# A change to a kernel

A Trainium2 kernel in Tile for eight cores. Each change is traced through the code before it is run; then its result is given, and at the end why.

## The inputs

From the reference program:

~~~python
D_MODEL = 1024
BATCH = 1
SEQ = 512
DEPTH = 1
CHUNK = 64
N_META = 16
D_CONV = D_MODEL // 4
CONV_WIDTH = 31
N_Q_HEADS = 8
N_KV_HEADS = 2
HEAD_DIM = 64
D_ATTN = N_Q_HEADS * HEAD_DIM
D_KV = N_KV_HEADS * HEAD_DIM
WINDOW = 128
N_PREV_CHUNKS = WINDOW // CHUNK - 1
N_HGRN_HEADS = 4
HGRN_DIM = 64
D_HGRN = N_HGRN_HEADS * HGRN_DIM
D_MIX = D_CONV + D_ATTN + D_HGRN
IN_SPLITS = (2 * D_CONV, D_ATTN, D_KV, D_KV, D_HGRN, D_HGRN, D_HGRN, D_HGRN)
D_IN_PROJ = 2 * D_CONV + D_ATTN + 2 * D_KV + 4 * D_HGRN
N_GROUPS = 4
EXPERTS_PER_GROUP = 8
N_EXPERTS = N_GROUPS * EXPERTS_PER_GROUP
TOP_K = 2
D_EXPERT = D_MODEL // 4
EPS = 1e-6
kernel_name = "hymba_chunked_conv_swa_hgrn2_hmoe"
_drawn_inputs = setup_float32
def setup_float32(seed: int = 0) -> dict:
    key = jax.random.key(0)
    ks = jax.random.split(key, 24)
    def n(k, shape, scale):
        return scale * jax.random.normal(k, shape, jnp.float32)
    return {
        "x": n(ks[0], (BATCH, SEQ, D_MODEL), 1.0),
        "meta_tokens": n(ks[1], (N_META, D_MODEL), 1.0),
        "mix_norm": 1.0 + n(ks[2], (DEPTH, D_MODEL), 0.02),
        "w_in": n(ks[3], (DEPTH, D_MODEL, D_IN_PROJ), D_MODEL ** -0.5),
        "conv_dw_w": n(ks[4], (DEPTH, CONV_WIDTH, D_CONV), CONV_WIDTH ** -0.5),
        "conv_dw_b": n(ks[5], (DEPTH, D_CONV), 0.02),
        "conv_ln_g": 1.0 + n(ks[6], (DEPTH, D_CONV), 0.02),
        "conv_ln_b": n(ks[7], (DEPTH, D_CONV), 0.02),
        "attn_sinks": n(ks[8], (DEPTH, N_Q_HEADS), 0.5),
        "hgrn_lb_logits": n(ks[9], (DEPTH, D_HGRN), 0.5),
        "hgrn_norm_g": 1.0 + n(ks[10], (DEPTH, D_HGRN), 0.02),
        "w_out": n(ks[11], (DEPTH, D_MIX, D_MODEL), D_MIX ** -0.5),
        "ffn_norm": 1.0 + n(ks[12], (DEPTH, D_MODEL), 0.02),
        "w_router_group": n(ks[13], (DEPTH, D_MODEL, N_GROUPS), D_MODEL ** -0.5),
        "b_router_group": n(ks[14], (DEPTH, N_GROUPS), 0.01),
        "w_router_expert": n(ks[15], (DEPTH, D_MODEL, N_EXPERTS), D_MODEL ** -0.5),
        "b_router_expert": n(ks[16], (DEPTH, N_EXPERTS), 0.01),
        "w_exp_gate": n(ks[17], (DEPTH, N_EXPERTS, D_MODEL, D_EXPERT), D_MODEL ** -0.5),
        "w_exp_up": n(ks[18], (DEPTH, N_EXPERTS, D_MODEL, D_EXPERT), D_MODEL ** -0.5),
        "w_exp_down": n(ks[19], (DEPTH, N_EXPERTS, D_EXPERT, D_MODEL), D_EXPERT ** -0.5),
        "final_norm": 1.0 + n(ks[20], (D_MODEL,), 0.02),
    }
def setup_float32(seed=0):
    import zlib
    import numpy as np
    out = dict(_drawn_inputs(seed))
    spreads = {}
    factors = {'conv_ln_g': 9.369,
     'conv_ln_b': 3.949,
     'attn_sinks': 15.319,
     'hgrn_norm_g': 11.845,
     'b_router_group': 11.442,
     'b_router_expert': 12.745,
     'final_norm': 8.67,
     'ffn_norm': 2.673}
    for name, (base, spread) in spreads.items():
        noise = np.random.default_rng([zlib.crc32(name.encode()), seed]).standard_normal(out[name].shape)
        drawn = base * np.exp(spread * noise) if base else spread * noise
        out[name] = __import__('jax').numpy.asarray(drawn.astype(out[name].dtype))
    for name, factor in factors.items():
        out[name] = (out[name] * factor).astype(out[name].dtype)
    return out
def setup_inputs():
    return {k: jnp.asarray(v).astype(jnp.bfloat16) for k, v in setup_float32(0).items()}
~~~

## The kernel

This version passes the check below. Parts that the changes do not touch are left out, as marked.

~~~python
import numpy as np
import ml_dtypes
import concourse.tile as tile
import concourse.bass as bass
from concourse import mybir
BF = mybir.dt.bfloat16
F32 = mybir.dt.float32
F16 = mybir.dt.float16
I32 = mybir.dt.int32
U8 = mybir.dt.uint8
ALU = mybir.AluOpType
AF = mybir.ActivationFunctionType
AX = mybir.AxisListType
G8 = [list(range(8))]
EPS = 1e-6
C = 96
DBG = None
def input_shard_spec():
    return {}
def _consts():
    bf = ml_dtypes.bfloat16
    r = np.arange(128)
    ident = np.eye(128)
    iota1 = np.tile(np.arange(1, C + 1)[None], (128, 1))
    lt = (r[:, None] < r[None, :])
    i4 = np.tile(np.eye(32), (4, 1))
    pq = (r[:, None] % 32 == r[None, :] % 32)
    sa = np.zeros((128, 2, 32))
    for a in range(2):
        for k in range(128):
            sa[k, a, 16 * a + k % 16] = 1
    cb = np.concatenate([ident, lt, pq, i4, iota1, sa.reshape(128, 64)], axis=1).astype(bf)
    dist = np.full((128, 4, 208), 1.0e9, np.float32)
    for j in range(4):
        for rr in range(128):
# ... lines 36 to 39 left out
            ok = (kk >= 0) & ((kc == qc) | (kc == qc - 1))
            dist[rr, j, :192] = np.where(ok, np.abs(qpos - (16 + kk)), 1.0e9)
            dist[rr, j, 192:] = np.abs(qpos - np.arange(16))
    masks = np.zeros((128, 6, 128), np.uint8)
    for li, m in enumerate((0, 1, 2, 4, 8, 16)):
        for s in range(32):
            for t in range(32):
                if m == 0:
                    v = s == t
                else:
                    v = (s // (2 * m) == t // (2 * m)) and (s % (2 * m) < m) and (t % (2 * m) >= m)
                if v:
                    for i in range(4):
                        masks[32 * i + s, li, t::32] = 1
    return cb, dist.reshape(128, 832), masks.reshape(128, 768)
def kernel(tc, ins, outs):
    nc = tc.nc
    cb_np, dist_np, mask_np = _consts()
    cb_d = nc.inline_tensor(cb_np, name="cb_const")
    dist_d = nc.inline_tensor(dist_np, name="dist_const")
    mask_d = nc.inline_tensor(mask_np, name="mask_const")
    eye_d = nc.inline_tensor(np.eye(8, dtype=np.float32), name="eye_const")
    slope_d = nc.inline_tensor(np.array([[-8.0 * 2.0 ** -(i + 1)] for i in range(8)], np.float32), name="slope_const")
    V, S, P, T = nc.vector, nc.scalar, nc.gpsimd, nc.tensor
    def dbg(name, ap):
        if DBG is not None:
            DBG(nc, name, ap)
    with tc.sbuf_pool(name="sb", bufs=1) as sb, tc.psum_pool(name="ps", bufs=1) as pp:
        shared = {"X": "s1", "fin_": "s1", "xTb": "s1", "part": "s2", "whi": "s2", "XgT": "s3", "xt": "s3", "Yg": "s4", "wt": "s4", "Z0": "s5", "wlo": "s5",
                  "tg": "s6", "dist": "s6", "sgl": "s7", "sm": "s7", "jk": "s9", "sqj": "s9"}
        def st(shape, dt, name):
            return sb.tile(shape, dt, name=name, tag=shared.get(name, name))
        def pb(name, n=512, dt=F32):
            return pp.tile([128, n], dt, name=name, tag="b", bufs=4)
        def ph(name):
            return pp.tile([128, 2, 512], F32, name=name, tag="h", bufs=2)
        pid = nc.sync.partition_id()
        oth = pid + 1 - 2 * (pid % 2)
        half = pid // 2
        quad = pid // 4
        D_ = nc.sync.dma_start
        xt = st([128, 5, 1024], BF, "xt")
        x = ins["x"]
        for a in range(4):
            S.dma_start(out=xt[:, a, :], in_=x[0, a * 128:(a + 1) * 128, :])
        S.dma_start(out=xt[0:16, 4, :], in_=ins["meta_tokens"][:, :])
        NCB = 128 * 3 + 32 + C + 64
        cb = st([128, NCB], BF, "cb")
        D_(out=cb[:], in_=cb_d[:, :])
        ident, lt, pqb, i4 = cb[:, 0:128], cb[:, 128:256], cb[:, 256:384], cb[:, 384:416]
        iota1 = cb[:, 416:416 + C]
        sa = cb[:, 416 + C:480 + C].rearrange("p (a t) -> p a t", a=2)
        gm8 = st([8, 128], BF, "gm8")
        D_(out=gm8[:], in_=ins["mix_norm"][0, :].rearrange("(k p) -> k p", p=128))
# ... lines 94 to 97 left out
        def ldw(col0, n, start):
            D_(out=wt[:, :, col0:col0 + n], in_=w_in[0, :, bass.ds(start, n)].rearrange("(k p) c -> p k c", p=128))
# ... lines 100 to 115 left out
        D_(out=masks[:], in_=mask_d[:, :].rearrange("p (l t) -> p l t", l=6))
        dist = st([128, 4, 208], F32, "dist")
        D_(out=dist[:], in_=dist_d[:, :].rearrange("p (j t) -> p j t", j=4))
        oh8 = st([128, 8], F32, "oh8")
        D_(out=oh8[:], in_=eye_d[bass.ds(pid, 1), :].to_broadcast([128, 8]))
        slope = st([128, 1], F32, "slope")
        D_(out=slope[:], in_=slope_d[bass.ds(pid, 1), :].to_broadcast([128, 1]))
        sink_b = st([128, 1], BF, "sink_b")
        D_(out=sink_b[:], in_=ins["attn_sinks"][0:1, bass.ds(pid, 1)].to_broadcast([128, 1]))
        ngb = st([128, 32], BF, "ngb")
        D_(out=ngb[:], in_=ins["hgrn_norm_g"][0:1, bass.ds(pid * 32, 32)].to_broadcast([128, 32]))
        cvb = st([64, 3, 256], BF, "cvb")
        D_(out=cvb[:, 0, :], in_=ins["conv_dw_b"][0:1, :].to_broadcast([64, 256]))
        D_(out=cvb[:, 1, :], in_=ins["conv_ln_g"][0:1, :].to_broadcast([64, 256]))
        D_(out=cvb[:, 2, :], in_=ins["conv_ln_b"][0:1, :].to_broadcast([64, 256]))
        wo = st([128, 8, 1024], BF, "wo")
        w_out = ins["w_out"]
        D_(out=wo[:, 0:2, :], in_=w_out[0, 0:256, :].rearrange("(k p) n -> p k n", p=128))
        for r in range(8):
            D_(out=wo[16 * r:16 * r + 16, 2:6, :], in_=w_out[0, 256 + 64 * r:320 + 64 * r, :].rearrange("(c p) n -> p c n", p=16))
        for r in range(8):
            D_(out=wo[16 * r:16 * r + 16, 6:8, :], in_=w_out[0, 768 + 32 * r:800 + 32 * r, :].rearrange("(c p) n -> p c n", p=16))
        wgu = st([128, 4, 8, 512], BF, "wgu")
        wdn = st([128, 4, 2, 1024], BF, "wdn")
        def load_expert(g, after=None):
            if after is not None:
                P.tensor_copy(wgu[0:1, g, 0, 0:1], after)
                P.tensor_copy(wgu[0:1, g, 0, 256:257], after)
                P.tensor_copy(wdn[0:1, g, 0, 0:1], after)
            D_(out=wgu[:, g, :, 0:256], in_=ins["w_exp_gate"][0, bass.ds(pid + 8 * g, 1), :, :].rearrange("e (k p) f -> p (e k) f", p=128))
            D_(out=wgu[:, g, :, 256:512], in_=ins["w_exp_up"][0, bass.ds(pid + 8 * g, 1), :, :].rearrange("e (k p) f -> p (e k) f", p=128))
            D_(out=wdn[:, g], in_=ins["w_exp_down"][0, bass.ds(pid + 8 * g, 1), :, :].rearrange("e (k p) f -> p (e k) f", p=128))
        load_expert(0)
        x_own = st([128, 2, 256], BF, "x_own")
# ... lines 150 to 154 left out
        for q in range(4):
            cs = slice(256 * q, 256 * q + 256)
            for a2 in range(2):
                D_(out=x_own[32 * q + 16 * a2:32 * q + 16 * a2 + 16, :, :], in_=x[0].rearrange("(j a r) f -> a r j f", j=2, a=2)[a2, bass.ds(pid * 16, 16), :, cs])
            D_(out=gffn[32 * q:32 * q + 32, :], in_=ins["ffn_norm"][0:1, cs].to_broadcast([32, 256]))
            D_(out=gfin[32 * q:32 * q + 32, :], in_=ins["final_norm"][cs].rearrange("(o d) -> o d", o=1).to_broadcast([32, 256]))
        rb_b = st([64, 36], BF, "rb_b")
        D_(out=rb_b[:, 0:4], in_=ins["b_router_group"][0:1, :].to_broadcast([64, 4]))
        D_(out=rb_b[:, 4:36], in_=ins["b_router_expert"][0:1, :].to_broadcast([64, 32]))
        load_expert(1)
        ones_b = st([128, 128], BF, "ones_b")
        V.memset(ones_b[:], 1.0)
        negh = st([128, 5], F32, "negh")
        V.memset(negh[:], -0.5)
# ... lines 169 to 171 left out
        V.memset(warm[:], 0.0)
        wps = ph("wps")
        for i in range(9):
            T.matmul(wps[:, 0, :], ones_b[:], warm[:], start=True, stop=True)
        ATh = st([128, 4, 128], BF, "ATh")
        ATl = st([128, 4, 128], BF, "ATl")
        P.memset(ATh[:], 0.0)
        P.memset(ATl[:], 0.0)
        D = st([128, 4, 32], F32, "D")
# ... lines 181 to 197 left out
        identh = st([128, 128], F16, "identh")
        V.tensor_copy(identh[:], ident)
        identf = st([128, 128], F32, "identf")
        V.tensor_copy(identf[:], ident)
        pqf = st([128, 128], F32, "pqf")
        P.tensor_copy(pqf[:], pqb)
        xTb = st([128, 8, 528], BF, "xTb")
        gmp = pb("gmp", 8, BF)
        T.transpose(gmp[:, 0:8], gm8[:], ident[0:8, 0:8])
        gmix = st([128, 8], F32, "gmix")
        V.tensor_copy(gmix[:], gmp[:, 0:8])
        sqj = st([128, 1024], BF, "sqj")
        for a in (0, 1, 2, 3, 4):
            M = 128 if a < 4 else 16
            c0 = 16 + 128 * a if a < 4 else 0
            xp = pb("xp", 1024, BF)
            for k in range(8):
                T.transpose(xp[:, k * M:(k + 1) * M], xt[0:M, a, k * 128:(k + 1) * 128], ident[0:M, 0:M])
            V.tensor_copy(xTb[:, :, c0:c0 + M], xp[:, 0:8 * M].rearrange("p (k t) -> p k t", k=8))
            S.activation(sqj[0:M], xt[0:M, a, :], AF.Square, accum_out=ss[0:M, a:a + 1])
        whi = st([128, 8, 480], F16, "whi")
        wlo = st([128, 8, 288], F16, "wlo")
        def scale_w(c0, c1, l1, eng):
            for k in range(8):
                if eng is V:
                    V.tensor_scalar(whi[:, k, c0:c1], wt[:, k, c0:c1], gmix[:, k:k + 1], None, ALU.mult)
                else:
                    S.activation(whi[:, k, c0:c1], wt[:, k, c0:c1], AF.Copy, scale=gmix[:, k:k + 1])
            for k in range(8):
                V.scalar_tensor_tensor(wlo[:, k, c0:l1], wt[:, k, c0:l1], gmix[:, k:k + 1], whi[:, k, c0:l1], ALU.mult, ALU.subtract)
        scale_w(0, 128, 128, V)
        scale_w(128, 480, 288, S)
        P.tensor_scalar(ss[:], ss[:], 1.0 / 1024, EPS, ALU.mult, ALU.add)
        rst = st([128, 5], F32, "rst")
        P.tensor_tensor(rst[:], ss[:], negh[:], ALU.pow)
        rsth = st([128, 5], F32, "rsth")
        P.tensor_scalar(rsth[:], rst[:], 0.5, None, ALU.mult)
        rsp = ph("rsp")
        for (b, c0, a, n) in ((0, 0, 4, 16), (0, 16, 0, 128), (0, 144, 1, 128), (1, 0, 2, 128), (1, 128, 3, 128)):
            T.matmul(rsp[:, b, c0:c0 + n], rst[:, a:a + 1].to_broadcast([128, 128]), identf[:, 0:n], start=True, stop=True)
        rsH = st([128, 272], F32, "rsH")
        S.activation(rsH[0:64, :], rsp[0:64, 0, 0:272], AF.Copy, scale=0.5)
# ... lines 240 to 296 left out
        def small_level(li, kt, qt):
            pl = ph("pl")
            for H in range(2):
                hs = slice(64 * H, 64 * H + 64)
                for b2 in range(2):
                    for i in range(4):
                        c = b2 * 128 + i * 32
                        T.matmul(pl[32 * i:32 * i + 32, H, b2 * 32:b2 * 32 + 32], kt[hs, c:c + 32], qt[hs, c:c + 32], start=True, stop=True, tile_position=(64 * H, 32 * i))
            return lambda: V.copy_predicated(D[:].rearrange("p (h b) t -> p h (b t)", h=2), masks[:, li, :].rearrange("p (h t) -> p h t", h=2), pl[:, :, 0:64])
        def split(hi_, lo_, src):
            S.copy(hi_, src)
            V.tensor_sub(lo_, src, hi_)
# ... lines 309 to 315 left out
        Q, K = Qs[0][:], kk[:, 16:272]
        m, li = 1, 0
        while m <= 128:
# ... lines 319 to 322 left out
                    def diag():
                        for i in range(4):
                            bl = slice(32 * i, 32 * i + 32)
                            S.copy(ATh[bl, :, bl], D[bl, :, :])
                            P.tensor_sub(ATl[bl, :, bl], D[bl, :, :], ATh[bl, :, bl])
# ... lines 328 to 342 left out
                def store(m=m, pl=pl):
                    if m == 32:
                        for i in (0, 2):
                            r_, c_ = slice(32 * i, 32 * i + 32), slice(32 * i + 32, 32 * i + 64)
                            split(ATh[r_, :, c_].rearrange("p (h b) t -> p h b t", h=2), ATl[r_, :, c_].rearrange("p (h b) t -> p h b t", h=2),
                                  pl[r_, :, 0:64].rearrange("p h (b t) -> p h b t", b=2))
                    elif m == 64:
                        split(ATh[0:64, :, 64:128].rearrange("p (h b) t -> p h b t", h=2), ATl[0:64, :, 64:128].rearrange("p (h b) t -> p h b t", h=2),
                              pl[0:64, :, 0:128].rearrange("p h (b t) -> p h b t", b=2))
                    else:
                        split(E128[0][:], E128[1][:], pl[:, :, 0:128])
# ... lines 354 to 356 left out
            def vw(ap):
                return ap.rearrange("p (n h m) -> p n h m", h=2, m=m)
# ... lines 359 to 363 left out
            Q, K = Qn, Kn
# ... lines 365 to 403 left out
        for H in range(2):
# ... lines 405 to 410 left out
            for j in range(4):
                cp = (V.tensor_copy, V.tensor_copy, P.tensor_copy, S.copy)[j]
                d0 = (14 if H == 0 else 286) - j
                cp(Hs[32 * j:32 * j + 32, :, d0:d0 + 272 - c0], chl[rows, :, c0:])
        sk = st([128, 1], F32, "sk")
        V.tensor_copy(sk[:], sink_b[:])
        sink8 = st([128, 1], F32, "sink8")
        V.tensor_scalar(sink8[:], sk[:], 8.0, None, ALU.mult)
        S.activation(dist[:], dist[:], AF.Copy, scale=slope[:])
        pA = pb("pA")
        pAm = pb("pAm", 64)
# ... lines 422 to 426 left out
        ka = st([64, 528], F16, "ka")
        S.copy(qa[:], pA[0:64, :])
        V.tensor_mul(ka[:, 0:512], pA[64:128, :], rsF[64:128, 16:528])
        V.tensor_mul(ka[:, 512:528], pAm[64:128, 0:16], rsF[64:128, 0:16])
        gg = st([128, 4, 32], F32, "gg")
        ug = st([128, 4, 32], F32, "ug")
        for a in (4, 0, 1, 2, 3):
            pv = pb("pv")
            M = 128 if a < 4 else 16
            c0 = 16 + a * 128 if a < 4 else 0
            for k in range(8):
                lv = xTb[:, k, c0:c0 + M]
                T.matmul(pv[0:M, 0:160], lv, whi[:, k, 192:352], start=(k == 0), stop=(k == 7), skip_group_check=True)
                if k < 7:
                    T.matmul(pv[0:M, 0:96], lv, wlo[:, k, 192:288], start=False, stop=False, skip_group_check=True)
                if k == 6:
                    T.matmul(pv[0:M, 0:96], xTb[:, 7, c0:c0 + M], wlo[:, 7, 192:288], start=False, stop=False, skip_group_check=True)
            S.activation(ivh[0:M, a, :], pv[0:M, 0:64], AF.Copy, scale=rst[0:M, a:a + 1])
            V.scalar_tensor_tensor(ivl[0:M, a, :], pv[0:M, 0:64], rst[0:M, a:a + 1], ivh[0:M, a, :], ALU.mult, ALU.subtract)
            S.activation(vb[0:M, a, :], pv[0:M, 96:160], AF.Copy, scale=rst[0:M, a:a + 1])
            if a < 4:
                S.activation(ug[:, a, :], pv[:, 64:96], AF.Copy, scale=rsth[:, a:a + 1])
        S.activation(gg[:], ug[:], AF.Tanh)
        V.scalar_tensor_tensor(gg[:], gg[:], 1.0, ug[:], ALU.add, ALU.mult)
        V.tensor_tensor(gg[:], gg[:], ngb[:].unsqueeze(1).to_broadcast([128, 4, 32]), ALU.mult)
        sm = st([128, 4, 208], F32, "sm")
        for j in range(4):
            sp = pb("sp", 208)
            lo_k = 0 if j == 0 else 128 * j - 64
            c0 = 64 if j == 0 else 0
            if j == 0:
                T.matmul(sp[:, 0:64], qa[:, 0:128], ka[:, 0:64], start=True, stop=True)
            T.matmul(sp[:, c0:192], qa[:, j * 128:(j + 1) * 128], ka[:, lo_k:128 * j + 128], start=True, stop=True)
            T.matmul(sp[:, 192:208], qa[:, j * 128:(j + 1) * 128], ka[:, 512:528], start=True, stop=True)
            V.scalar_tensor_tensor(sm[:, j, :], sp[:, 0:208], rst[:, j:j + 1], dist[:, j, :], ALU.mult, ALU.add)
        mx = st([128, 4], F32, "mx")
        V.tensor_reduce(mx[:], sm[:], AX.X, ALU.max)
        V.tensor_scalar(mx[:], mx[:], sink8[:], -0.125, ALU.max, ALU.mult)
        pr = st([128, 4, 208], F16, "pr")
        den = st([128, 4], F32, "den")
        for j in range(4):
            S.activation(pr[:, j, :], sm[:, j, :], AF.Exp, bias=mx[:, j:j + 1], scale=0.125, accum_out=den[:, j:j + 1])
        esk = st([128, 4], F32, "esk")
        S.activation(esk[:], mx[:], AF.Exp, bias=sk[:])
# ... lines 471 to 473 left out
        for j in range(4):
            if j < 2:
                V.tensor_scalar(pr[:, j, :], pr[:, j, :], rden[:, j:j + 1], None, ALU.mult)
            else:
                S.activation(pr[:, j, :], pr[:, j, :], AF.Copy, scale=rden[:, j:j + 1])
        pcv = pb("pcv")
        for b in range(4):
            i = 0
            for h in range(2):
                for m in range(8):
                    lv = Hs[:, h, 4 * m + 128 * b:4 * m + 128 * b + 128]
                    T.matmul(pcv[:, b * 32:b * 32 + 32], lv, cwd[:, m, :], start=(i == 0), stop=(i == 15))
                    i += 1
        csend = st([128, 4, 32], F32, "csend")
        S.copy(csend[:].rearrange("p b c -> p (b c)"), pcv[:, 0:128])
        inc_c = cc.remote_dma_broadcast_einops(crecv[:], csend[:], remote_sem=cc.sems[0], rearrange="R (S p) b c -> S (b p) R c", sizes=dict(b=4))
        oh = pb("oh")
# ... lines 491 to 493 left out
            def three(h_, l_, c_):
                ops.extend([(h_, ivh[:, c_, :]), (h_, ivl[:, c_, :]), (l_, ivh[:, c_, :])])
# ... lines 496 to 506 left out
        hr = st([128, 4], F32, "hr")
        V.tensor_reduce(hr[:], osq[:].rearrange("p (b e) -> p b e", b=4), AX.X, ALU.add)
        V.tensor_scalar(hr[:], hr[:], 1.0 / 64, EPS, ALU.mult, ALU.add)
        P.tensor_tensor(hr[:], hr[:], negh[:, 0:4], ALU.pow)
        V.tensor_tensor(gg[:], gg[:], hr[:].unsqueeze(2).to_broadcast([128, 4, 32]), ALU.mult)
        yh = st([128, 4, 32], F32, "yh")
        V.tensor_tensor(yh[:], gg[:], oh[:, 0:256].rearrange("p (b e) -> p b e", b=4)[:, :, 0:32], ALU.mult)
        dbg("yh", yh[:].rearrange("p b e -> p (b e)"))
        yb = st([128, 4, 2, 32], BF, "yb")
        S.copy(yb[:, :, 0, :], yh[:])
        V.tensor_sub(yb[:, :, 1, :], yh[:], yb[:, :, 0, :])
        pyt = pb("pyt", 512, BF)
        for tb in range(4):
            T.transpose(pyt[0:64, tb * 128:(tb + 1) * 128], yb[:, tb].rearrange("p h e -> p (h e)"), ident)
        hsend = st([64, 512], BF, "hsend")
        V.tensor_copy(hsend[:].rearrange("c (s b p) -> c b s p", s=8, b=4), pyt[0:64, :].rearrange("c (b s p) -> c b s p", b=4, s=8))
        inc_h = cc.remote_dma_broadcast_einops(Yh[:], hsend[:], remote_sem=cc.sems[2], rearrange="R (c p) (S t) -> S (R p) c t", sizes=dict(c=4, t=64))
        cc.wait_inc(cc.sems[0], inc_c, acquire=[crecv[:]])
        cvf = st([64, 3, 256], F32, "cvf")
        S.copy(cvf[:, 0, :], cvb[:, 0, :])
        S.activation(cvf[:, 1:3, :], cvb[:, 1:3, :], AF.Copy, scale=0.5)
        z = st([64, 256], F32, "z")
        V.tensor_add(z[:], crecv[:].rearrange("p r c -> p (r c)"), cvf[:, 0, :])
# ... lines 530 to 533 left out
        rv = st([64, 1], F32, "rv")
        V.tensor_scalar(rv[:], mv[:, 1:2], EPS, None, ALU.add)
        P.tensor_tensor(rv[:], rv[:], negh[0:64, 0:1], ALU.pow)
        V.tensor_scalar(z[:], z[:], mv[:, 0:1], rv[:], ALU.subtract, ALU.mult)
        V.tensor_mul(z[:], z[:], cvf[:, 1, :])
        V.tensor_add(z[:], z[:], cvf[:, 2, :])
        ez = st([64, 256], F32, "ez")
        S.activation(ez[:], z[:], AF.Tanh)
        V.scalar_tensor_tensor(z[:], ez[:], 1.0, z[:], ALU.add, ALU.mult)
        zb = st([64, 2, 256], BF, "zb")
        S.copy(zb[:, 0, :], z[:])
        V.tensor_sub(zb[:, 1, :], z[:], zb[:, 0, :])
        pct = pb("pct", 256, BF)
        for h_ in range(2):
            for k in range(2):
                T.transpose(pct[:, (h_ * 2 + k) * 64:(h_ * 2 + k + 1) * 64], zb[:, h_, k * 128:(k + 1) * 128], ident[0:64, 0:64])
        Yc = st([128, 4, 64], BF, "Yc")
        V.tensor_copy(Yc[:].rearrange("p c t -> p (c t)"), pct[:])
# ... lines 552 to 555 left out
        pT2 = pb("pT2", 512, F16)
        pTs = st([128, 512], F16, "pTs")
        for j in range(4):
            T.transpose(pT[:, j * 128:(j + 1) * 128], pr[:, j, 64:192], identh)
            if j > 0:
                T.transpose(pT2[64:128, j * 128:(j + 1) * 128], pr[:, j, 0:64], identh, tile_position=(0, 64))
            T.transpose(pT2[0:16, j * 128:(j + 1) * 128], pr[:, j, 192:208], identh, tile_position=(0, 0))
        S.copy(pTs[:], pT[:])
        V.tensor_copy(pTp[64:128, 128:512], pT2[64:128, 128:512])
        V.tensor_copy(pTm[0:16, :], pT2[0:16, :])
        asend = st([64, 512], F16, "asend")
        po = pb("po")
        for j in range(4):
            sl = slice(j * 128, (j + 1) * 128)
            T.matmul(po[0:64, sl], vb[:, j, :], pTs[:, sl], start=True, stop=False)
            if j > 0:
                T.matmul(po[0:64, sl], vb[:, j - 1, :], pTp[:, sl], start=False, stop=False)
            T.matmul(po[0:64, sl], vb[:, 4, :], pTm[:, sl], start=False, stop=True)
        S.copy(asend[:].rearrange("c (s b p) -> c b s p", s=8, b=4), po[0:64, :].rearrange("c (b s p) -> c b s p", b=4, s=8))
        dbg("asend", asend[:])
        inc_a = cc.remote_dma_broadcast_einops(Ya[:], asend[:], remote_sem=cc.sems[1], rearrange="R (c p) (S t) -> S (R p) c t", sizes=dict(c=4, t=64))
        cc.wait_inc(cc.sems[1], inc_a, acquire=[Ya[:]])
        cc.wait_inc(cc.sems[2], inc_h, acquire=[Yh[:]])
        mixers.__exit__(None, None, None)
        load_expert(2, Yh[0:1, 0, 0:1])
        gfp = pb("gfp", 8, BF)
        T.transpose(gfp[:, 0:8], gf8[:], ident[0:8, 0:8])
        gfc = st([128, 8], F32, "gfc")
        V.tensor_copy(gfc[:], gfp[:, 0:8])
        wrh = st([128, 8, 36], BF, "wrh")
        wrf = st([128, 8, 36], F32, "wrf")
        wrl = st([128, 8, 36], BF, "wrl")
        V.tensor_tensor(wrf[:], wr[:], gfc[:].unsqueeze(2).to_broadcast([128, 8, 36]), ALU.mult)
        V.tensor_copy(wrh[:], wrf[:])
        V.tensor_sub(wrl[:], wrf[:], wrh[:])
        pw = pb("pw")
        kts = [(Yh[:, 0], 6), (Yh[:, 1], 7), (Yh[:, 2], 6), (Yh[:, 3], 7), (Yc[:, 0], 0), (Yc[:, 1], 1), (Yc[:, 2], 0), (Yc[:, 3], 1)] + \
              [(Ya[:, c], 2 + c) for c in range(4)]
        for i, (yt, kr) in enumerate(kts):
            for j in range(2):
                for q_ in range(4):
                    T.matmul(pw[32 * q_:32 * q_ + 32, j * 256:(j + 1) * 256], yt[:, 32 * j:32 * j + 32], wo[:, kr, q_ * 256:(q_ + 1) * 256],
                             start=(i == 0 and j == 0), stop=(i == 11), tile_position=(0, 32 * q_), skip_group_check=True)
        h = st([128, 2, 256], F32, "h")
        hh = st([128, 2, 256], BF, "hh")
        hl_ = st([128, 2, 256], BF, "hl_")
        for j in range(2):
            V.tensor_add(h[:, j, :], pw[:, j * 256:(j + 1) * 256], x_own[:, j, :])
            S.copy(hh[:, j, :], h[:, j, :])
        for j in range(2):
            V.tensor_sub(hl_[:, j, :], h[:, j, :], hh[:, j, :])
        dbg("h", h[:].rearrange("p j f -> p (j f)"))
        jk = st([128, 256], F32, "jk")
        jk2 = st([128, 256], F32, "jk2")
        def rowscale(hj, name, n):
            s_ = st([128, n], F32, "s_" + name)
            for i, hp in enumerate(hj):
                if i == 0:
                    S.activation(jk[:], hp, AF.Square, accum_out=s_[:, i:i + 1])
                else:
                    V.scalar_tensor_tensor(jk2[:], hp, 1.0, hp, ALU.mult, ALU.mult, accum_out=s_[:, i:i + 1])
            pS = pb("ps_" + name, 64)
            T.matmul(pS[:, 0:n], pqf[:], s_[:], start=True, stop=True)
            r_ = st([128, n], F32, "r_" + name)
            V.tensor_scalar(r_[:], pS[:, 0:n], 1.0 / 1024, EPS, ALU.mult, ALU.add)
            P.tensor_tensor(r_[:], r_[:], negh[:, 0:n], ALU.pow)
            return r_
        X = st([128, 8, 512], BF, "X")
        cw8 = st([128, 4, 32], BF, "cw8")
        dispatch = tc.collective(replica_groups=G8, shared_outs=[X[:], cw8[:]], sems=2)
        cc = dispatch.__enter__()
        xT = st([128, 4, 4, 2, 32], BF, "xT")
        s2 = st([128, 2], F32, "s2")
        for j in range(2):
            S.activation(jk[:], h[:, j, :], AF.Square, accum_out=s2[:, j:j + 1])
        for hl, src in ((0, hh), (1, hl_)):
            xtp = pb("xtp", 512, BF)
            for fb in range(2):
                for j in range(2):
                    T.transpose(xtp[:, (fb * 2 + j) * 128:(fb * 2 + j + 1) * 128], src[:, j, fb * 128:(fb + 1) * 128], ident)
            for fb in range(2):
                (S.copy if hl == fb else V.tensor_copy)(xT[:, 2 * hl + fb].rearrange("p q j t -> p j q t"),
                                                       xtp[:, fb * 256:(fb + 1) * 256].rearrange("p (j q t) -> p j q t", j=2, q=4))
        pS = pb("pS", 64)
        T.matmul(pS[:, 0:2], pqf[:], s2[:], start=True, stop=True)
        for j in range(2):
            T.matmul(pS[32 * j:32 * j + 32, 2:3], pqf[:, 0:32], s2[:, j:j + 1], start=True, stop=True, tile_position=(0, 32 * j), skip_group_check=True)
        r2 = st([128, 3], F32, "r2")
        V.memset(r2[:], 1.0)
        V.tensor_scalar(r2[:, 0:2], pS[:, 0:2], 1.0 / 1024, EPS, ALU.mult, ALU.add)
        V.tensor_scalar(r2[0:64, 2:3], pS[0:64, 2:3], 1.0 / 1024, EPS, ALU.mult, ALU.add)
        P.tensor_tensor(r2[:], r2[:], negh[:, 0:3], ALU.pow)
        xs = st([128, 2, 256], BF, "xs")
        for j in range(2):
            V.scalar_tensor_tensor(xs[:, j, :], h[:, j, :], r2[:, j:j + 1], gffn[:], ALU.mult, ALU.mult)
        inc_x = cc.remote_dma_broadcast_einops(X[:], xs[:].rearrange("p j f -> p (j f)"), remote_sem=cc.sems[0], repeat="R (x p) f -> S (R p) x f", sizes=dict(x=8))
        prt = pb("prt", 64)
# ... lines 653 to 658 left out
        lg = st([64, 36], F32, "lg")
        V.scalar_tensor_tensor(lg[:], prt[0:64, 0:36], r2[0:64, 2:3], rb_b[:], ALU.mult, ALU.add)
        dbg("lg", lg[:])
        gmx = st([64, 1], F32, "gmx")
        V.tensor_reduce(gmx[:], lg[:, 0:4], AX.X, ALU.max)
        pen = st([64, 4], F32, "pen")
        V.tensor_scalar(pen[:], lg[:, 0:4], gmx[:], -1.0e30, ALU.is_lt, ALU.mult)
        ngm = st([64, 1], F32, "ngm")
        V.tensor_scalar(ngm[:], gmx[:], -1.0, None, ALU.mult)
        eg = st([64, 4], F32, "eg")
        gs = st([64, 1], F32, "gs")
        S.activation(eg[:], lg[:, 0:4], AF.Exp, bias=ngm[:], accum_out=gs[:])
        le = st([64, 32], F32, "le")
        V.tensor_tensor(le[:].rearrange("p (g e) -> p g e", g=4), lg[:, 4:36].rearrange("p (g e) -> p g e", g=4),
                        pen[:].unsqueeze(2).to_broadcast([64, 4, 8]), ALU.add)
        top = st([64, 8], F32, "top")
        V.max(top[:], le[:])
        nm1 = st([64, 1], F32, "nm1")
        V.tensor_scalar(nm1[:], top[:, 0:1], -1.0, None, ALU.mult)
        ee = st([64, 32], F32, "ee")
        S.activation(ee[:], le[:], AF.Exp, bias=nm1[:])
        e2 = st([64, 1], F32, "e2")
        S.activation(e2[:], top[:, 1:2], AF.Exp, bias=nm1[:])
        dn = st([64, 1], F32, "dn")
        V.scalar_tensor_tensor(dn[:], e2[:], 1.0, gs[:], ALU.add, ALU.mult)
        V.reciprocal(dn[:], dn[:])
        ms2 = st([64, 32], F32, "ms2")
        V.tensor_scalar(ms2[:], le[:], top[:, 1:2], dn[:], ALU.is_ge, ALU.mult)
        cs_ = st([64, 32], BF, "cs_")
        V.tensor_mul(cs_[:], ee[:], ms2[:])
        dbg("comb", ee[:])
        wps2 = ph("wps2")
        for i in range(8):
            T.matmul(wps2[:, 0, :], ones_b[:], xs[:].rearrange("p j f -> p (j f)"), start=True, stop=True)
        inc_w = cc.remote_dma_broadcast_einops(cw8[:], cs_[:], remote_sem=cc.sems[1], repeat="R (a p) f -> S (R p) a f", sizes=dict(a=4))
        cc.wait_inc(cc.sems[0], inc_x, acquire=[X[:]])
        cc.wait_inc(cc.sems[1], inc_w, acquire=[cw8[:]])
        dispatch.__exit__(None, None, None)
        load_expert(3, cw8[0:1, 0, 0:1])
        wsel = st([128, 16, 8], F32, "wsel")
        V.tensor_tensor(wsel[:], cw8[:].rearrange("p a (g c) -> p (a g) c", g=4), oh8[:].unsqueeze(1).to_broadcast([128, 16, 8]), ALU.mult)
        w = st([128, 16], F32, "w")
        V.tensor_reduce(w[:], wsel[:], AX.X, ALU.add)
        mk = st([128, 16], BF, "mk")
        V.tensor_scalar(mk[:], w[:], 0.0, None, ALU.is_gt)
        pc = pb("pc", 64)
        T.matmul(pc[:, 0:16], lt, mk[:], start=True, stop=False, skip_group_check=True)
        for s_ in range(1, 4):
            T.matmul(pc[:, 4 * s_:16], ones_b[:], mk[:, 0:16 - 4 * s_], start=False, stop=(s_ == 3), skip_group_check=True)
        pos = st([128, 16], F32, "pos")
        V.scalar_tensor_tensor(pos[:], pc[:, 0:16], 1.0, mk[:], ALU.add, ALU.mult)
        wtb = st([128, 4], BF, "wtb")
        with nc.allow_low_precision("one nonzero bf16 term"):
            V.tensor_reduce(wtb[:], w[:].rearrange("p (a g) -> p a g", g=4), AX.X, ALU.add)
        NS = 4 * C
        sel = st([128, 4, NS], BF, "sel")
        XgT = st([128, 8, NS], BF, "XgT")
        cT = st([128, 3, 4, 128], BF, "cT")
        wsl = st([128, 3], F32, "wsl")
        Yg = st([128, 3, 1024], BF, "Yg")
        act = st([128, 4, 2, C], BF, "act")
        tg = st([128, 4, 2 * C], F32, "tg")
        sgl = st([128, 4, 2 * C], F32, "sgl")
        part = st([128, 4, 1024], BF, "part")
        flip = [0]
        pys = {}
        def evac(out, in_):
            flip[0] ^= 1
            (V.tensor_copy if flip[0] else S.copy)(out, in_)
        for gp in range(2):
            for a in range(4):
                for g in (2 * gp, 2 * gp + 1):
                    V.tensor_scalar(sel[:, a, g * C:(g + 1) * C], iota1, pos[:, a * 4 + g:a * 4 + g + 1], None, ALU.is_equal)
        for gp in range(2):
            for k in range(8):
                pg = pb("pg")
                for a in range(4):
                    lv = X[:, (k // 2) * 2 + a % 2, (a // 2) * 256 + (k % 2) * 128:(a // 2) * 256 + (k % 2) * 128 + 128]
                    T.matmul(pg[:, 0:2 * C], lv, sel[:, a, gp * 2 * C:(gp + 1) * 2 * C], start=(a == 0), stop=(a == 3))
                evac(XgT[:, k, gp * 2 * C:(gp + 1) * 2 * C], pg[:, 0:2 * C])
            for g in (2 * gp, 2 * gp + 1):
                pgu = pb("pgu")
                for ft in range(4):
                    for k in range(8):
                        T.matmul(pgu[:, ft * C:(ft + 1) * C], wgu[:, g, k, ft * 128:(ft + 1) * 128], XgT[:, k, g * C:(g + 1) * C], start=(k == 0), stop=(k == 7))
                S.activation(tg[:, g], pgu[:, 0:2 * C], AF.Tanh, scale=0.5)
                V.scalar_tensor_tensor(sgl[:, g], tg[:, g], 1.0, pgu[:, 0:2 * C], ALU.add, ALU.mult)
                V.scalar_tensor_tensor(act[:, g].rearrange("p h s -> p (h s)"), sgl[:, g], 0.5, pgu[:, 2 * C:4 * C], ALU.mult, ALU.mult)
                for n in range(2):
                    for h2 in range(2):
                        for i in range(3):
                            u = 3 * g + i
                            if u % 4 == 0 and n == 0 and h2 == 0:
                                pys[u // 4] = ph("py")
                            c_ = 32 * (u % 4)
                            T.matmul(pys[u // 4][c_:c_ + 32, n, :], act[:, g, h2, 32 * i:32 * i + 32], wdn[:, g, h2, n * 512:(n + 1) * 512],
                                     start=(h2 == 0), stop=(h2 == 1), tile_position=(0, c_), skip_group_check=True)
                if g > 0:
                    V.tensor_copy(Yg[:, g - 1, 0:512], pys[g - 1][:, 0, :])
                    S.copy(Yg[:, g - 1, 512:1024], pys[g - 1][:, 1, :])
        pws = pb("pws", 64)
        for i in range(3):
            for a in range(4):
                T.matmul(pws[:, i:i + 1], sel[:, a, i * 128:(i + 1) * 128], wtb[:, a:a + 1], start=(a == 0), stop=(a == 3))
        V.tensor_copy(wsl[:], pws[:, 0:3])
        for i in range(3):
            pt = pb("pct2", 512, BF)
            for a in range(4):
                T.transpose(pt[:, a * 128:(a + 1) * 128], sel[:, a, i * 128:(i + 1) * 128], ident)
            S.activation(cT[:, i].rearrange("p a t -> p (a t)"), pt[:], AF.Copy, scale=wsl[:, i:i + 1])
        Z = [st([128, 2, 1024], BF, "Z%d" % j) for j in range(2)]
        fin_ = st([128, 2, 8, 256], BF, "fin_")
        fin = [fin_[:, j] for j in range(2)]
        fo = [st([128, 256], BF, "fo%d" % j) for j in range(2)]
        h2_ = [st([128, 256], F32, "h2_%d" % j) for j in range(2)]
        def store(j):
            for a2 in range(2):
                (nc.sync if a2 == 0 else nc.scalar).dma_start(
                    out=outs[0][0].rearrange("(j a r) (q f) -> j a r q f", j=2, a=2, q=4)[j, a2],
                    in_=fin[j].rearrange("r (q a) f -> a r q f", a=2)[a2])
        with tc.collective(replica_groups=G8, shared_outs=[Z[0][:], Z[1][:], fin_[:]], sems=4) as cc:
            incs = []
            for j in range(2):
                for a in (2 * j, 2 * j + 1):
                    for n in range(2):
                        pq2 = pb("pq2")
                        for i in range(3):
                            T.matmul(pq2[:], cT[:, i, a, :], Yg[:, i, n * 512:(n + 1) * 512], start=(i == 0), stop=(i == 2))
                        evac(part[:, a, n * 512:(n + 1) * 512], pq2[:])
                incs.append(cc.remote_dma_broadcast_einops(Z[j][:].rearrange("p a f -> p (a f)"), part[:, 2 * j:2 * j + 2, :].rearrange("p a f -> p (a f)"),
                                                           remote_sem=cc.sems[j], rearrange="R (S p) f -> S (R p) f"))
            incs2 = []
            for j in range(2):
                cc.wait_inc(cc.sems[j], incs[j], acquire=[Z[j][:]])
                pz = pb("pz", 256)
                for q_ in range(4):
                    for a2 in range(2):
                        T.matmul(pz[32 * q_:32 * q_ + 32, :], sa[:, a2, :], Z[j][:, a2, q_ * 256:(q_ + 1) * 256], start=(a2 == 0), stop=(a2 == 1), tile_position=(0, 32 * q_), skip_group_check=True)
                V.tensor_add(h2_[j][:], pz[:], h[:, j, :])
                r3 = rowscale([h2_[j][:]], "fin%d" % j, 1)
                V.scalar_tensor_tensor(fo[j][:], h2_[j][:], r3[:], gfin[:], ALU.mult, ALU.mult)
                if j == 1:
                    cc.wait_inc(cc.sems[2], incs2[0], acquire=[fin[0]])
                    store(0)
                incs2.append(cc.remote_dma_broadcast_einops(fin[j], fo[j][:], remote_sem=cc.sems[2 + j], repeat="R (x p) f -> S (R p) x f", sizes=dict(x=8)))
            cc.wait_inc(cc.sems[3], incs2[1], acquire=[fin[1]])
            store(1)
~~~

## The check

Each version is built for the chip and then run in the instruction-level simulator with its race detector on. The run must end, and the outputs must be finite and agree with the reference within bounds. A version can fail by a data race, a semaphore race, a deadlock, NaN or inf, wrong values, a read of memory that it has not written, or a refusal by the build. The simulator fills memory that was never written with NaN and refuses most reads of bytes that still belong to an earlier tile. Tile gives a tile its slot at its first write; tiles of one tag take their slots in the order in which the code first writes them, while other ready work may be reordered; a deadlock over slots is found when the kernel is built.

## Change 1, to the kernel above

~~~diff
--- before.py
+++ after.py
@@ -66,7 +66,7 @@
             DBG(nc, name, ap)
     with tc.sbuf_pool(name="sb", bufs=1) as sb, tc.psum_pool(name="ps", bufs=1) as pp:
         shared = {"X": "s1", "fin_": "s1", "xTb": "s1", "part": "s2", "whi": "s2", "XgT": "s3", "xt": "s3", "Yg": "s4", "wt": "s4", "Z0": "s5", "wlo": "s5",
-                  "tg": "s6", "dist": "s6", "sgl": "s7", "sm": "s7", "jk": "s9", "sqj": "s9"}
+                  "tg": "s6", "dist": "s6", "sgl": "s7", "sm": "s7", "jk": "s9", "sqj": "s9", "ovf": "wo", "wo": "wo"}
         def st(shape, dt, name):
             return sb.tile(shape, dt, name=name, tag=shared.get(name, name))
         def pb(name, n=512, dt=F32):
@@ -577,6 +577,11 @@
         cc.wait_inc(cc.sems[1], inc_a, acquire=[Ya[:]])
         cc.wait_inc(cc.sems[2], inc_h, acquire=[Yh[:]])
         mixers.__exit__(None, None, None)
+        part = st([128, 4, 1024], BF, "part")
+        P.memset(part[:], 0.0)
+        thr = st([1, 5], F32, "thr")
+        for i in range(5):
+            P.memset(thr[:, i:i + 1], float(C * (i + 1)))
         load_expert(2, Yh[0:1, 0, 0:1])
         gfp = pb("gfp", 8, BF)
         T.transpose(gfp[:, 0:8], gf8[:], ident[0:8, 0:8])
@@ -705,8 +710,17 @@
         T.matmul(pc[:, 0:16], lt, mk[:], start=True, stop=False, skip_group_check=True)
         for s_ in range(1, 4):
             T.matmul(pc[:, 4 * s_:16], ones_b[:], mk[:, 0:16 - 4 * s_], start=False, stop=(s_ == 3), skip_group_check=True)
+        for s_ in range(4):
+            T.matmul(pc[:, 16:20], ones_b[:], mk[:, 4 * s_:4 * s_ + 4], start=False, stop=(s_ == 3), skip_group_check=True)
         pos = st([128, 16], F32, "pos")
         V.scalar_tensor_tensor(pos[:], pc[:, 0:16], 1.0, mk[:], ALU.add, ALU.mult)
+        nx = st([1, 5], F32, "nx")
+        nxc = st([1, 4, 5], F32, "nxc")
+        V.tensor_tensor(nxc[:], pc[0:1, 16:20].unsqueeze(2).to_broadcast([1, 4, 5]), thr[:].unsqueeze(1).to_broadcast([1, 4, 5]), ALU.is_gt)
+        V.tensor_reduce(nx[:, 0:4], nxc[:], AX.X, ALU.add)
+        V.tensor_reduce(nx[:, 4:5], nx[:, 0:4], AX.X, ALU.add)
+        nxi = st([1, 5], I32, "nxi")
+        V.tensor_copy(nxi[:], nx[:])
         wtb = st([128, 4], BF, "wtb")
         with nc.allow_low_precision("one nonzero bf16 term"):
             V.tensor_reduce(wtb[:], w[:].rearrange("p (a g) -> p a g", g=4), AX.X, ALU.add)
@@ -719,7 +733,6 @@
         act = st([128, 4, 2, C], BF, "act")
         tg = st([128, 4, 2 * C], F32, "tg")
         sgl = st([128, 4, 2 * C], F32, "sgl")
-        part = st([128, 4, 1024], BF, "part")
         flip = [0]
         pys = {}
         def evac(out, in_):
@@ -729,6 +742,7 @@
             for a in range(4):
                 for g in (2 * gp, 2 * gp + 1):
                     V.tensor_scalar(sel[:, a, g * C:(g + 1) * C], iota1, pos[:, a * 4 + g:a * 4 + g + 1], None, ALU.is_equal)
+        n_all = nc.values_load(nxi[0:1, 4:5], min_val=0, max_val=5)
         for gp in range(2):
             for k in range(8):
                 pg = pb("pg")
@@ -766,6 +780,54 @@
             for a in range(4):
                 T.transpose(pt[:, a * 128:(a + 1) * 128], sel[:, a, i * 128:(i + 1) * 128], ident)
             S.activation(cT[:, i].rearrange("p a t -> p (a t)"), pt[:], AF.Copy, scale=wsl[:, i:i + 1])
+        with tc.If(n_all > 0):
+            ovf = st([128, 8192], BF, "ovf")
+            XgX = ovf[:, 0:8 * C].rearrange("p (k s) -> p k s", k=8)
+            selX = ovf[:, 1024:1024 + 4 * C].rearrange("p (a s) -> p a s", a=4)
+            YgX = ovf[0:C, 2048:3072]
+            cTX = ovf[0:C, 3072:3584]
+            actX = ovf[:, 4096:4096 + 2 * C]
+            for g in range(4):
+                n_g = nc.values_load(nxi[0:1, g:g + 1], min_val=0, max_val=5)
+                with tc.For_i(0, n_g, 1):
+                    pg4 = pos[:].rearrange("p (a g) -> p a g", g=4)[:, :, g]
+                    V.tensor_scalar(pg4, pg4, -float(C), None, ALU.add)
+                    for a in range(4):
+                        V.tensor_scalar(selX[:, a, :], iota1, pos[:, a * 4 + g:a * 4 + g + 1], None, ALU.is_equal)
+                    for k in range(8):
+                        pg = pb("pgx")
+                        for a in range(4):
+                            lv = X[:, (k // 2) * 2 + a % 2, (a // 2) * 256 + (k % 2) * 128:(a // 2) * 256 + (k % 2) * 128 + 128]
+                            T.matmul(pg[:, 0:C], lv, selX[:, a, :], start=(a == 0), stop=(a == 3))
+                        evac(XgX[:, k, :], pg[:, 0:C])
+                    pgu = pb("pgux")
+                    for ft in range(4):
+                        for k in range(8):
+                            T.matmul(pgu[:, ft * C:(ft + 1) * C], wgu[:, g, k, ft * 128:(ft + 1) * 128], XgX[:, k, :], start=(k == 0), stop=(k == 7))
+                    S.activation(tg[:, g], pgu[:, 0:2 * C], AF.Tanh, scale=0.5)
+                    V.scalar_tensor_tensor(sgl[:, g], tg[:, g], 1.0, pgu[:, 0:2 * C], ALU.add, ALU.mult)
+                    V.scalar_tensor_tensor(actX, sgl[:, g], 0.5, pgu[:, 2 * C:4 * C], ALU.mult, ALU.mult)
+                    pyx = ph("pyx")
+                    for n in range(2):
+                        for h2 in range(2):
+                            T.matmul(pyx[0:C, n, :], actX[:, h2 * C:(h2 + 1) * C], wdn[:, g, h2, n * 512:(n + 1) * 512], start=(h2 == 0), stop=(h2 == 1))
+                    V.tensor_copy(YgX[:, 0:512], pyx[0:C, 0, :])
+                    S.copy(YgX[:, 512:1024], pyx[0:C, 1, :])
+                    pwx = pb("pwx", 64)
+                    for a in range(4):
+                        T.matmul(pwx[0:C, 0:1], selX[:, a, :], wtb[:, a:a + 1], start=(a == 0), stop=(a == 3))
+                    wsx = st([128, 1], F32, "wsx")
+                    V.tensor_copy(wsx[0:C], pwx[0:C, 0:1])
+                    pt = pb("pctx", 512, BF)
+                    for a in range(4):
+                        T.transpose(pt[0:C, a * 128:(a + 1) * 128], selX[:, a, :], ident)
+                    S.activation(cTX, pt[0:C, :], AF.Copy, scale=wsx[0:C])
+                    for a in range(4):
+                        for n in range(2):
+                            px = pb("px")
+                            T.matmul(px[:], cTX[:, a * 128:(a + 1) * 128], YgX[:, n * 512:(n + 1) * 512], start=True, stop=True)
+                            pv_ = part[:, a, n * 512:(n + 1) * 512]
+                            V.tensor_add(pv_, px[:], pv_)
         Z = [st([128, 2, 1024], BF, "Z%d" % j) for j in range(2)]
         fin_ = st([128, 2, 8, 256], BF, "fin_")
         fin = [fin_[:, j] for j in range(2)]
@@ -784,7 +846,7 @@
                         pq2 = pb("pq2")
                         for i in range(3):
                             T.matmul(pq2[:], cT[:, i, a, :], Yg[:, i, n * 512:(n + 1) * 512], start=(i == 0), stop=(i == 2))
-                        evac(part[:, a, n * 512:(n + 1) * 512], pq2[:])
+                        V.tensor_add(part[:, a, n * 512:(n + 1) * 512], pq2[:], part[:, a, n * 512:(n + 1) * 512])
                 incs.append(cc.remote_dma_broadcast_einops(Z[j][:].rearrange("p a f -> p (a f)"), part[:, 2 * j:2 * j + 2, :].rearrange("p a f -> p (a f)"),
                                                            remote_sem=cc.sems[j], rearrange="R (S p) f -> S (R p) f"))
             incs2 = []
~~~

### Trace

1. Hunks in order.
- The tag map gains "ovf" and "wo", both on tag "wo".
- After `mixers.__exit__`, `part` is created early (tag s2) and zeroed on Pool. A new `thr` [1,5] is filled.
- Four more matmuls go into `pc[:, 16:20]`. New tiles `nx`, `nxc` and `nxi` follow.
- The old `part` allocation is dropped.
- `values_load` of `nxi[0:1, 4:5]` is added before the expert loop.
- A `tc.If` holds four `For_i` loops that use ovf, pos, tg, sgl, part and PSUM tags b and h.
- The final `evac` into part becomes `V.tensor_add` with part.

2. Tag "wo". `wo` is [128,8,1024] bf16, 16384 bytes per partition. `ovf` is [128,8192] bf16, also 16384 bytes, so the slot does not grow. Does anything read wo after ovf's first write? wo's last printed readers are the `T.matmul(pw[...], ... wo[:, kr, ...])` loop, with i from 0 to 11. ovf is first written in the If, which needs n_all, which needs cw8, which comes after h, which reads pw. The slot is free by data flow.

3. `part` on s2. `whi` [128,8,480] F16 is 7680 bytes and part is 8192, so the slot size is unchanged. whi's printed readers end with the pv loop `whi[:, k, 192:352]`; some projection lines are left out, but they feed Q, K and the conv, all written before `mixers.__exit__`. First writes under s2 come in the order whi, part. Could the Pool memset hold up Pool work that those whi readers need? Slots follow code order and the memset is ready only once whi is released, so no printed cycle exists. GpSimd may write SBUF. The memset covers all 4x1024 columns.

4. `thr` holds 96, 192, 288, 384 and 480, written column by column, so all five columns exist before `nxc` reads them.

5. The `pc` group. The first matmul, `T.matmul(pc[:, 0:16], lt, mk[:], start=True...)`, clears the written bits of the whole 2 KiB bank on all four quadrants, as the Trainium skill's PSUM page says. The three ones-matmuls touch columns 4:16, 8:16 and 12:16 only. Columns 16:20 are therefore still clear: s_=0 overwrites, and s_=1, 2, 3 add. Slices are mk[:,0:4], 4:8, 8:12 and 12:16, which are the four a blocks by g. Each column sums a over 128 partitions, giving the expert's token count. Does the missing `start` lose anything? No: a start there would clear bits of columns 0:16, and none follows. `pc` has 64 columns, so 20 fits.

6. Count arithmetic. `nxc` compares pc[0:1,16:20] expanded to [1,4,5] with thr expanded to [1,4,5]. One input is PSUM and one SBUF, legal for VectorE. The reduce over X gives [1,4]; the second reduce gives the total. Is max_val=5 a true bound? A token belongs to one group, and a core owns one expert per group (pid + 8g), so the four counts sum to at most 512. One expert with 512 exceeds all five thresholds, giving 5; splitting cannot raise it, since each extra pass needs 96 further tokens. nx is fp32, so no low-precision check is involved, and small integers convert exactly to I32.

7. `values_load` needs nxi, and so follows the vector chain behind cw8. Could an engine block on it before that core's own sends? nxi depends on `cc.wait_inc(cc.sems[1], inc_w...)`, which is written after both broadcasts, so sends precede it in the schedule. The pid-based DMAs of load_expert(3) do not depend on `values_load`. No cross-core cycle is visible.

8. Is the branch taken? The mean count is 512*2/32 = 32. The earlier version drops anything over C = 96 and passes, so overflow is very likely absent: n_all = 0 on every core and the body is built but not run. Its correctness in the build still matters.

9. Body shapes.
- XgX uses columns 0..767, selX 1024..1407, YgX 2048..3071, cTX 3072..3583, actX 4096..4287: disjoint within 8192.
- pgx is [128,96]. pgux is 384 fp32 columns, within a bank.
- pyx[0:96, n, :] puts one 512-column bank per n, K=128, M=96.
- pctx transposes selX [128,96] into [96,128] blocks, bf16 in a bf16 tile.
- px contracts 96 partitions of cTX and YgX, both starting at partition 0.
- Output starts are all partition 0, an allowed tile position.
- `scale=wsx[0:C]` matches 96 partitions and is written just before.

10. Loop values, had a trip run. The first trip subtracts 96 from pos, so original ranks 97..192 become 1..96 and match iota1; unselected zeros become -96 and never match. A second trip takes 193..288. With n_g = 5 the last covers 481..512. tg[:, g] and sgl[:, g] are rewritten after their main-loop uses. Result adds into the zeroed part. The logic is consistent.

11. PSUM slots. The h tiles before the If are pys[0..2]; pys[2] is evacuated at g=3, so pyx gets a slot. Each b tile in the body is read before its slot is needed again: pgx by evac, pgux by act, pwx by wsx, pctx by cTX, px by the add. At most four live at once is never exceeded.

12. ovf is first written inside the g=0 For_i and used in later For_i bodies. Would that break slot assignment? Its tile() call stands in the If scope, every body writes its slices before reading them, and Tile generates the waits. How the builder scopes such a first write is not stated; this remains the open point. The printed lines show no cycle, since wo has been released before.

13. Final add. `V.tensor_add(part..., pq2[:], part...)` has one PSUM and one SBUF input and the same elements in place. part is zero from the memset, so the result is bf16(pq2), the value evac gave. The send of part follows by tile dependency. fin_ (s1, after X) and Z0 (s5, after wlo) now wait for X's If readers too, which end earlier in code order.

14. Space. New tiles thr, nx, nxc, nxi and wsx are tiny; ovf and part reuse slots. The total cannot be formed, as allocations are left out.

15. Weighing. No race, wrong value or unwritten read follows from the printed lines. The riskiest new access is ovf's first write in a nested loop on wo's slot, closed by the pw matmuls being wo's last use and preceding nxi by data. The leftover risk is a build objection to the dynamic block. The forecast is a pass.

Verdict before the run: it passes the check (chance of passing: 70 in 100).

### Result

The version deadlocked.

~~~text
concourse.bass_interp.DeadlockException: Deadlock detected!
Tile s2_1249 (needed by I-1250, InstActivation from kernel.py::635) is waiting for a slot of tag 's2' (without tag= or offset=, a tile's tag is its name) of pool 'sb' (bufs=1); all of that tag's slots are held by part_1112.
If the tiles on a line above must be live at the same time, raise bufs= for their tag or give some of them another tag.
Core 0, ins I-1251, InstActivation from kernel.py::635 deadlocked waiting for instruction I-1250, InstActivation from kernel.py::635 to complete in instruction I-1251
Core 0, ins I-1267, InstMatmult from kernel.py::645 deadlocked waiting for instruction I-1251, InstActivation from kernel.py::635 to complete in instruction I-1267
Core 0, ins I-1267, InstMatmult from kernel.py::645 deadlocked waiting for instruction I-1250, InstActivation from kernel.py::635 to complete in instruction I-1267
Core 0, ins I-1268, InstMatmult from kernel.py::647 deadlocked waiting for instruction I-1250, InstActivation from kernel.py::635 to complete in instruction I-1268
Core 0, ins I-1268, InstMatmult from kernel.py::647 deadlocked waiting for instruction I-1267, InstMatmult from kernel.py::645 to start in instruction I-1268
Core 0, ins I-1269, InstMatmult from kernel.py::647 deadlocked waiting for instruction I-1251, InstActivation from kernel.py::635 to complete in instruction I-1269
Core 0, ins I-1269, InstMatmult from kernel.py::647 deadlocked waiting for instruction I-1267, InstMatmult from kernel.py::645 to start in instruction I-1269
Core 0, ins I-1272, InstTensorScalarPtr from kernel.py::650 deadlocked waiting for instruction I-1269, InstMatmult from kernel.py::647 to complete in instruction I-1272
Core 0, ins I-1272, InstTensorScalarPtr from kernel.py::650 deadlocked waiting for instruction I-1268, InstMatmult from kernel.py::647 to complete in instruction I-1272
Core 0, ins I-1272, InstTensorScalarPtr from kernel.py::650 deadlocked wa
~~~

## Trying a fix

The message says that the tile first written by I-1250, an activation of line 635, waits for a slot of tag 's2' held by part_1112. Line 635 is `S.activation(jk[:], h[:, j, :], AF.Square, accum_out=s2[:, j:j + 1])`. `st` tags a tile by `shared.get(name, name)`, so `s2 = st([128, 2], F32, "s2")` falls on the tag that `whi` and `part` share. Before the change its first write stood between theirs. Now `P.memset(part[:], 0.0)` comes first, and `part` lives until its sends, which need X, then `xs`, `r2` and lines 645 and 647, which read `s2`: a cycle. Lines 645, 647 and 650 wait behind line 635 and are themselves links of this cycle; the message is cut at I-1272. `s2` needs a slot outside that tag. Renaming the tile keeps the early zeroing and adds only 8 bytes per partition before padding. No other printed tile name equals a shared tag by accident.

~~~diff
--- before.py
+++ after.py
@@ -631,5 +631,5 @@
         cc = dispatch.__enter__()
         xT = st([128, 4, 4, 2, 32], BF, "xT")
-        s2 = st([128, 2], F32, "s2")
+        s2 = st([128, 2], F32, "s_h2")
         for j in range(2):
             S.activation(jk[:], h[:, j, :], AF.Square, accum_out=s2[:, j:j + 1])
~~~

With its own tag the [128, 2] tile gets a slot at once, and tag s2 holds only `whi` and then `part`, whose order is free of a cycle. The cost is 8 bytes per partition plus padding, a small risk since the total is not printed. The larger risk is a second fault hidden by the first: `ovf` first written inside a `For_i`, or an ordering of the dynamic block against the collectives. A pass is somewhat more likely than not. Chance of passing: 66 in 100.

The patched version passed the check.

The run confirms the rename: with it the change builds without a deadlock and passes the check. The patched version was not run on a chip. The patch cures the fault: the two live tiles no longer share a slot, no order is added and the early zeroing stays. It gives up only the small space named. The pass does not show that the `If` body works when it runs, since the overflow count is likely 0.

## Why change 1 failed

With one slot per tag, a tile written later waits until the earlier holder's last use. The tag comes from the fallback in `tag=shared.get(name, name)`. In the passing kernel `part` was first written by the late `evac`, after the matmuls on `pqf` had read the statistic for the last time. That order alone made the accidental sharing harmless.

On a chip. The build stops while the instructions are being ordered, so no program exists and nothing reaches a chip.

The trace in hindsight. Step 3 went wrong: "First writes under s2 come in the order whi, part." It listed the tag's users from the `shared` map alone. Listing all `st` calls whose resulting tag is "s2" would have given three users in the printed lines, and following `part` to `part[:, 2 * j:2 * j + 2, :]` in the final collective would have closed the cycle.

Step 3's "no printed cycle exists" was false for the same reason, and so was step 15's claim that the leftover risk was a build objection to the dynamic block. Step 14's note that `part` reuses a slot was true, but it stopped at size without asking about lifetime.

Step 12 left open how the builder scopes the first write of `ovf`. The patched version built and passed with that write unchanged, so it was no obstacle to this check.

To carry over. When a change moves a tile's first write earlier on a one-slot tag, list every tile that resolves to that tag, names that fall through to the default included, and check that none first written later is needed before the moved tile's last use.
